# A change to a kernel

A Trainium2 kernel in raw Bass. Each change is traced through the code before it is run; then its result is given, and at the end why.

## The inputs

From the reference program:

~~~python
D_MODEL = 2048
BATCH = 1
SEQ = 256
DEPTH = 2
N_A_LAYERS = DEPTH // 2
N_B_LAYERS = DEPTH - N_A_LAYERS
S5_WIDTH = D_MODEL
S5_GROUP = 16
S5_GROUPS = S5_WIDTH // S5_GROUP
S5_STATE = 64
DT_MIN = 1e-3
DT_MAX = 1e-1
FOX_HEAD_DIM = 128
FOX_HEADS = D_MODEL // FOX_HEAD_DIM
FOX_WIDTH = FOX_HEADS * FOX_HEAD_DIM
Q_BLOCK = 128
RMS_EPS = 1e-6
NEG_INF = -1e30
F32 = jnp.float32
CHUNK = 64
EPS = 1e-6
NEG_INF_2 = -1e30
ROPE_BASE = 10000.0
RET_HEADS = 8
RET_DK = 128
RET_DV = 256
RET_QK_W = RET_HEADS * RET_DK
RET_V_W = RET_HEADS * RET_DV
MLA_HEADS = 16
MLA_Q_RANK = 512
MLA_KV_RANK = 512
MLA_NOPE = 128
MLA_ROPE = 64
MLA_DV = 128
MLA_V_W = MLA_HEADS * MLA_DV
N_BRANCH = 2
IN_SPLITS = (RET_QK_W, RET_QK_W, RET_V_W, RET_V_W, MLA_Q_RANK, MLA_KV_RANK, MLA_ROPE, MLA_V_W, N_BRANCH * D_MODEL)
D_IN = 2 * RET_QK_W + 2 * RET_V_W + MLA_Q_RANK + MLA_KV_RANK + MLA_ROPE + MLA_V_W + N_BRANCH * D_MODEL
_drawn_inputs = setup_inputs
def setup_inputs(seed=0):
    out = dict(first_inputs(seed))
    for name, value in second_inputs(seed + 1).items():
        if name != "x":
            out[name + "_2"] = value
    return out
def setup_inputs(seed=0):
    import zlib
    import numpy as np
    out = dict(_drawn_inputs(seed))
    spreads = {}
    factors = {'s5_a_re': 8.0,
     's5_b_glu': 8.0,
     'kv_norm': 3.648,
     'b_mod_2': 8.0,
     'g_norm_2': 8.0,
     'g_cq_2': 8.0,
     'g_ckv_2': 8.0,
     'w_uq_2': 5.787,
     'g_final_2': 2.82}
    for name, (base, spread) in spreads.items():
        noise = np.random.default_rng([zlib.crc32(name.encode()), seed]).standard_normal(out[name].shape)
        drawn = base * np.exp(spread * noise) if base else spread * noise
        out[name] = __import__('jax').numpy.asarray(drawn.astype(out[name].dtype))
    for name, factor in factors.items():
        out[name] = (out[name] * factor).astype(out[name].dtype)
    return out
~~~

## The kernel

This version passes the check below. Parts that the changes do not touch are left out, as marked.

~~~python
from contextlib import ExitStack
import math
import numpy as np
import concourse.bass as bass
from concourse import mybir
F32 = mybir.dt.float32
F32R = mybir.dt.float32r
I32 = mybir.dt.int32
ALU = mybir.AluOpType
ACT = mybir.ActivationFunctionType
AXX = mybir.AxisListType.X
P = 128
T = 256
D = 2048
KT = D // P
# ... lines 16 to 19 left out
TB = 64
NTB = T // TB
FOX_H, MLA_H, RET_H = 16, 16, 8
FOX_SCALE = 128 ** -0.5
MLA_SCALE = (128 + 64) ** -0.5
HG = 4
MLA_G = MLA_H // HG
BW = 2048
RAW, SPL = 4, 2
# ... lines 29 to 49 left out
JOBS, NBLOCKS = plan()
# ... lines 51 to 53 left out
VECS = ["norm_pre0", "norm_pre1", "norm_post0", "norm_post1", "kv_norm", "s5_d", "b_glu", "g_final",
# ... lines 55 to 87 left out
def hybrid_program(nc, x_t, wstream, modstream, vecs, s5_adt, s5_b, s5_c, fox_bf, positions,
                   eye, rope_inv, rope_swap, masks, decay, out):
    K = 1024
    BASE, TOP = 16512, 229344
    with ExitStack() as ctx:
        used = [BASE]
        def at(name, shape, dt, off):
            assert off + 4 * int(np.prod(shape[1:])) <= TOP, (name, off)
            return nc.alloc_sbuf_tensor_at(name, shape, dt, offset=off)
        def take(nbytes):
            o = used[0]
            used[0] += -(-nbytes // 32) * 32
            assert used[0] <= TOP, used[0]
            return o
# ... lines 102 to 109 left out
        whi = [at(f"whi{i}", [P, BW], F32R, o_hi + i * 8 * K) for i in range(SPL)]
        wlo = [at(f"wlo{i}", [P, BW], F32R, o_lo + i * 8 * K) for i in range(SPL)]
        modw = [at(f"modw{i}", [P, MODW], F32, o_mod + i * 4 * K) for i in range(2)]
        modacc = at("modacc", [P, MODW], F32, o_macc)
        w1, w2, w3 = (at(f"w{i + 1}", [P, KT, T], F32, o_w[i]) for i in range(3))
        stg = at("stg", [P, 2, 4, T], F32, o_stg)
        ident = at("ident", [P, P], F32, take(512))
        part = at("part", [P, P], F32, take(512))
# ... lines 118 to 124 stand in the diff
        gsc = at("gsc", [P, KT], F32, take(64))
        rstd = at("rstd", [P, T], F32, take(K))
        krope = at("krope", [P, T], F32, take(K))
        invf = at("invf", [P, 2], F32, take(32))
# ... lines 129 to 153 left out
        cqr = at("cqr", [P, 4, T], F32, o_cr)
        ckr = at("ckr", [P, 4, T], F32, o_cr + 4 * K)
        cqs = at("cqs", [P, 4, 2, T], F32R, o_h)
# ... lines 157 to 162 left out
        acc = [ctx.enter_context(nc.psum_tensor(f"acc{i}", [P, 512], F32)) for i in range(2)]
        bank = [ctx.enter_context(nc.psum_tensor(f"bank{i}", [P, 512], F32)) for i in range(6)]
# ... lines 165 to 167 left out
        def sem(name):
            if name not in sems:
                sems[name] = ctx.enter_context(nc.semaphore(name))
# ... lines 171 to 180 stand in the diff
            return ap2.rearrange("p (a m) -> p a m", a=1).to_broadcast([ap2.shape[0], n, ap2.shape[1]])
        def over(ap2, n):
            return ap2.rearrange("p (m a) -> p m a", a=1).to_broadcast([ap2.shape[0], ap2.shape[1], n])
        def tile(buf, i):
            if isinstance(i, int):
                return buf[:, i, :]
            return buf[:, bass.ds(i, 1), :].rearrange("p a t -> p (a t)")
# ... lines 188 to 193 left out
        def head_tile(g, t):
            if g % 2 == 0:
                return w1[:, t, :]
            return qkv_b[:, t, :] if t < 12 else w1[:, t + 2, :]
# ... lines 198 to 204 left out
        def blocks_of(eng, key, block, side=None, fresh=False):
            b0, _, nb, _ = JOBS[key]
# ... lines 207 to 223 left out
        def tiles_of(key, j, s):
            b0, t0, nb, per = JOBS[key]
            if per == 1:
                return [(j + t0, s + t0, j, 0)]
            before = sum(per[:s])
            return [(t0 + before + q, t0 + before + q, before + q, q) for q in range(per[s])]
# ... lines 230 to 238 left out
        def positive(j, n):
            return not isinstance(n, int) or n > 0
# ... lines 241 to 306 left out
        def _(act):
            link = linked(act, "act_step")
            def split_hi(n, s):
                slot = s % RAW
                act.wait_ge(raw_loaded[slot], n * 4 + (16 - 4 * slot))
                act.activation(whi[s % SPL][:, :], raw[slot][:, :], ACT.Copy).then_inc(w_hi_done, 1)
            def hi_piece(n, of, q):
                if q == 0:
                    act.wait_ge(raw_loaded[n % RAW], 16 * (n // RAW + 1))
# ... lines 316 to 332 stand in the diff
            def square_tile(name, buf, ready, n0):
                def side(j):
                    act.wait_ge(ready, n0 + j + 1)
                    if j >= 8:
                        act.wait_ge(sq_used, SQ_BEFORE[name] + j - 7)
                    act.activation(stg_tiles[:, j % 8, :], buf[:, j, :], ACT.Square).then_inc(sq_done, 1)
                return side
# ... lines 340 to 358 left out
            def attend_slot(a0, k, heads):
                if k + 1 < heads:
                    i, a = k + 1, a0 + k + 1
                    act.wait_ge(sem("att_max"), a + 1)
                    for n, (lo, hi) in enumerate(((0, 128), (128, 384))):
                        last = act.activation(smx[:, i % 2, lo:hi], smx[:, i % 2, lo:hi], ACT.Exp,
                                              bias=stat[:, i % 2, 2 + n:3 + n], accum_out=stat[:, i % 2, 4 + n:5 + n])
                    last.then_inc(sem("att_exp"), 1)
                if 0 <= k - 1 < heads:
                    i, a = k - 1, a0 + k - 1
                    act.wait_ge(sem("att_turned"), a + 1)
                    if a >= 2:
                        act.wait_ge(sem("att_out"), a - 1)
                    act.activation(ptx[:, i % 2, :], bank[2][:, 0:384], ACT.Copy)
                    act.activation(vtx[:, i % 2, :], bank[3][:, 0:256], ACT.Copy).then_inc(sem("att_copied"), 1)
# ... lines 374 to 387 left out
            for q in range(8):
                act.wait_ge(sem("b_turned"), q + 1)
                r, kt = divmod(q * 4, KT)
                act.activation(bt[r][:, kt:kt + 4, :], bank[q % 4][:, :].rearrange("p (a n) -> p a n", a=4), ACT.Copy
# ... lines 392 to 399 stand in the diff
                if b:
# ... lines 401 to 431 left out
            def glu_side(j):
                if j < 4:
                    if j >= 2:
                        act.wait_ge(sem("z_used"), j - 1)
# ... lines 436 to 445 stand in the diff
                    act.wait_ge(sq_used, SQ_BEFORE["mid"] + g - 1)
                act.wait_ge(sem("residual"), g + 1)
# ... lines 448 to 454 stand in the diff
                if j in (5, 7):
                    kind = (j - 5) // 2
# ... lines 457 to 464 stand in the diff
                    act.wait_ge(sem("forget_in"), 1)
                    link(act.activation(fcum[0:FOX_H, 1, :], fcum[0:FOX_H, 0, :], ACT.Abs))
                    act.activation(fcum[0:FOX_H, 1, :], fcum[0:FOX_H, 1, :], ACT.Exp, scale=-1.0).then_inc(sem("forget_exp"), 1)
# ... lines 468 to 474 stand in the diff
            attend_slot(0, -1, FOX_H)
            def z_gate(g):
                act.wait_ge(acc_summed, JOBS[(None, "foxz")][1] + 4 * g + 4)
                if g:
                    act.wait_ge(sem("silu_used"), g)
                act.activation(zsig[:, :, :], group(w1)(g), ACT.Sigmoid).then_inc(sem("silu_gate"), 1)
            def fox_side(j):
# ... lines 482 to 495 stand in the diff
                if l == 0:
# ... lines 497 to 503 left out
                    act.dma_start(dmat[:, :, :], decay).then_inc(sem("decay_loaded"), 16)
# ... lines 505 to 512 stand in the diff
                        act.wait_ge(sem("ret_turned"), r + 1)
                        if i >= 2:
# ... lines 515 to 521 stand in the diff
                        act.wait_ge(sem("gn_centred"), 4 * l + g + 1)
                        act.activation(stg_half(0), group(w2)(g), ACT.Square).then_inc(sem("gn_squared"), 1)
# ... lines 524 to 526 left out
                    if j % 4 == 2:
                        act.activation(group(w3)(g), group(w3)(g), ACT.Sigmoid).then_inc(sem("ga_gate"), 1)
                    if j == 15:
# ... lines 530 to 536 stand in the diff
                        act.wait_ge(sem("gn_normed"), 4 * l + 4)
# ... lines 538 to 544 stand in the diff
                        act.dma_start(away["gated_retention"], w2[:, :, :]).then_inc(sem("gated_away"), 16)
                    if j == 1:
                        squares(f"cq{l}", lambda g: cqr[:, :, :], lambda g: stg_half(0))
                    if j == 2:
# ... lines 549 to 556 stand in the diff
                    if j == 1:
                        root(f"ckv{l}")
                        split_x(f"ckv{l}", lambda g: ckr[:, :, :], cks, 0)
                    if j % 4 == 3:
                        g = j // 4
                        if g >= 2:
# ... lines 563 to 574 stand in the diff
                for g in range(4):
                    act.wait_ge(sem("att_stored"), a0 + 4 * g + 4)
                    act.activation(xs[:, 4 * g:4 * g + 4, 0, :], group(w2)(g), ACT.Copy).then_inc(x_hi_done, 1)
                def back_side(j):
                    if j < 4:
                        act.activation(group(w3)(j), group(w3)(j), ACT.Sigmoid).then_inc(sem("gb_gate"), 1)
                    if j == 0:
                        act.wait_ge(sem("gated_away"), 16 * (l + 1))
                        act.wait_ge(x_lo_done, SPLIT_BEFORE[f"mlagated{l}"] + 4)
# ... lines 584 to 600 stand in the diff
            link = linked(dve, "dve_step")
            def split_lo(n, s):
                dve.wait_ge(w_hi_done, n + 1)
                dve.tensor_tensor(out=wlo[s % SPL][:, :], in0=raw[s % RAW][:, :], in1=whi[s % SPL][:, :].bitcast(F32),
                                  op=ALU.subtract).then_inc(w_lo_done, 1)
            hi_pieces = [0]
            def lo_piece(n, of, q):
# ... lines 608 to 610 left out
                else:
                    dve.wait_ge(w_hi_done, n + 1)
                c = slice(q * BW // of, (q + 1) * BW // of)
                ins = dve.tensor_tensor(out=wlo[n % SPL][:, c], in0=raw[n % RAW][:, c], in1=whi[n % SPL][:, c].bitcast(F32),
# ... lines 615 to 621 stand in the diff
                    if mod:
                        dve.wait_ge(mod_reduced, 4 * mod)
                    dve.memset(modacc[:, :], 0.0).then_inc(mod_acc, 1)
                def one(j, s):
                    if mod is not None:
                        dve.wait_ge(mod_loaded[s % 2], j * 8 + (8 * (mod * MOD_STEPS - s % 2) + 16))
                        dve.wait_ge(mod_acc, j + (1 + (MOD_STEPS + 1) * mod))
                        dve.scalar_tensor_tensor(out=modacc[:, :], in0=modw[s % 2][:, :],
                                                 scalar=cact[:, bass.ds(j, 1)] if not isinstance(j, int) else cact[:, j:j + 1],
                                                 in1=modacc[:, :], op0=ALU.mult, op1=ALU.add).then_inc(mod_acc, 1)
                    piece, whole = pieces(key, j)
# ... lines 633 to 641 stand in the diff
                if mod is not None:
                    dve.wait_ge(mod_reduced, 4 * (mod + 1))
                    l, c = divmod(mod, MOD_CHUNKS)
                    b = VEC_AT[f"b_mod{l}"] + 8 * c
                    dve.tensor_tensor(out=modv[l][:, 8 * c:8 * c + 8], in0=bank[5][:, 0:8], in1=vec[:, b:b + 8],
                                      op=ALU.add).then_inc(mod_added, 1)
# ... lines 648 to 701 left out
            def rope(u, swapped, x, tmp, kind, n):
                dve.wait_ge(rope_swapped, u + 1)
                src = swapped.rearrange("p (a t) -> p a t", a=n)
                link(tt(tmp, src, bcast(trig[:, kind, 1, :], n), ALU.mult))
                link(tt(x, x, bcast(trig[:, kind, 0, :], n), ALU.mult))
                tt(x, x, tmp, ALU.add).then_inc(rope_done, 1)
            def attend_slot(a0, k, heads, scale, kind, finish):
                if k + 1 < heads:
                    i, a = k + 1, a0 + k + 1
                    dve.wait_ge(sem("att_scores"), a + 1)
                    if a >= 2:
                        dve.wait_ge(sem("att_turned"), a - 1)
                    link(dve.scalar_tensor_tensor(out=smx[:, i % 2, :], in0=bank[i % 2][:, 0:384], scalar=scale,
                                                  in1=mask[:, kind, :], op0=ALU.mult, op1=ALU.add))
                    dve.reduce_max(stat[:, i % 2, 0:1], smx[:, i % 2, 0:128], AXX)
                    link(dve.reduce_max(stat[:, i % 2, 1:2], smx[:, i % 2, 128:384], AXX))
                    dve.tensor_scalar(stat[:, i % 2, 2:4], stat[:, i % 2, 0:2], -1.0, None, ALU.mult).then_inc(sem("att_max"), 1)
                if 0 <= k < heads:
                    i, a = k, a0 + k
                    dve.wait_ge(sem("att_exp"), a + 1)
                    link(dve.reciprocal(stat[:, i % 2, 6:8], stat[:, i % 2, 4:6]))
                    dve.tensor_scalar(smx[:, i % 2, 0:128], smx[:, i % 2, 0:128], stat[:, i % 2, 6:7], None, ALU.mult)
                    dve.tensor_scalar(smx[:, i % 2, 128:384], smx[:, i % 2, 128:384], stat[:, i % 2, 7:8], None, ALU.mult
                                      ).then_inc(sem("att_probs"), 1)
                if 0 <= k - 2 < heads:
                    i, a = k - 2, a0 + k - 2
                    dve.wait_ge(sem("att_out"), a + 1)
                    finish(i, bank[4 + i % 2][:, 0:T]).then_inc(sem("att_stored"), 1)
# ... lines 730 to 774 left out
            tt(cact[:, :], cact[:, :], vec[:, VEC_AT["c"]:VEC_AT["c"] + KT], ALU.mult).then_inc(sem("cact_ready"), 1)
# ... lines 776 to 783 stand in the diff
                scanned = sem("s5_scanned")
# ... lines 785 to 823 left out
            def glu_side(j):
                if j < 4:
                    dve.wait_ge(sem("z_gate"), j + 1)
                    link(tt(stg_half(j), stg_half(j), group(w2)(j), ALU.mult))
                    tt(group(w1)(j), group(w1)(j), stg_half(j), ALU.mult).then_inc(sem("z_used"), 1)
                if j == 4:
# ... lines 830 to 848 stand in the diff
                    link(dve.tensor_copy(angs[0][:, :], posi[:, :]))
                if j in (4, 6):
                    kind = (j - 4) // 2
# ... lines 852 to 863 stand in the diff
                if j == 1:
# ... lines 865 to 867 left out
# ... lines 868 to 874 stand in the diff
                link(tt(gate, gate, z, ALU.mult))
                tt(x, x, gate, ALU.mult).then_inc(sem("silu_used"), 1)
            def fox_slot(k):
                attend_slot(0, k, FOX_H, 1.0, 0, lambda i, o: dve.tensor_copy(w3[:, i, :], o))
            def z_mul(g):
                dve.wait_ge(sem("att_stored"), 4 * g + 4)
                silu_mul(0, g, group(w1)(g), zsig[:, :, :], group(w3)(g))
            def fox_side(j):
                fox_slot(j)
# ... lines 884 to 897 stand in the diff
                silu0 = 4 + 8 * l
                mv = modv[l]
                link(dve.tensor_scalar(gsc[:, :], mv[:, KT:2 * KT], 1.0, None, ALU.add))
# ... lines 901 to 915 stand in the diff
                        r = RET_H * l + i
# ... lines 917 to 922 left out
                        tt(smx[:, i % 2, :], bank[i % 2][:, 0:384], dmat[:, i, :], ALU.mult).then_inc(sem("ret_decayed"), 1)
                        i -= 1
                    elif j < 15:
                        return
                    if i >= 0:
# ... lines 928 to 934 stand in the diff
# ... lines 935 to 940 left out
                    if j % 4 == 1:
                        dve.wait_ge(sem("gn_var"), n)
                        dve.tensor_scalar(vst, bank[1][:, :].rearrange("p (a t) -> p a t", a=2), EPS, None, ALU.add
                                          ).then_inc(sem("gn_eps"), 1)
                    if j % 4 == 2:
                        dve.wait_ge(sem("gn_root"), n)
# ... lines 947 to 961 stand in the diff
                    if j == 2:
                        rope(ROPE_L * l + 8, bank[4][:, 0:T], krope[:, :].rearrange("p (a t) -> p a t", a=1),
                             rstd[:, :].rearrange("p (a t) -> p a t", a=1), 1, 1)
                    if j % 4 == 3:
# ... lines 966 to 994 stand in the diff
                dve.wait_ge(acc_summed, JOBS[(l, "retproj")][1])
                def merge_side(j):
                    if j < 4:
                        dve.wait_ge(sem("gb_gate"), 4 * l + j + 1)
                        tt(group(w1)(j), group(w1)(j), group(w3)(j), ALU.mult).then_inc(sem("mla_weighed"), 1)
# ... lines 1000 to 1002 left out
                    if j >= 8:
                        t = 2 * (j - 8)
                        dve.wait_ge(acc_summed, JOBS[(l, "retproj")][1] + t + 2)
                        two = lambda b: b[:, t:t + 2, :]
                        link(tt(two(w3), two(w3), two(w2), ALU.mult))
                        ins = tt(two(w1), two(w1), two(w3), ALU.add)
                        if j % 2:
# ... lines 1010 to 1016 stand in the diff
                    split_x(f"merged{l}", group(w1), xs, g)
                dve.wait_ge(sem("residual_back"), 16 * (l + 1))
                def residual_side(j):
# ... lines 1020 to 1026 stand in the diff
                last = dve.scalar_tensor_tensor(out=w1[:, i, :], in0=h[:, i, :], scalar=vcol("g_final")(i), in1=rstd[:, :],
# ... lines 1028 to 1030 left out
        def _(pe):
            def project(key, x_split, fresh=None, cols=P, kts=KT, side=None, before_mod=None):
                b0 = JOBS[key][0]
                def one(j, s):
                    pe.wait_ge(w_lo_done, j + (b0 + 1))
                    w = (b0 + s) % SPL
                    for t, par, _, q in tiles_of(key, j, s):
                        if positive(j, t - 1):
                            pe.wait_ge(acc_summed, t - 1)
                        for k in range(kts):
# ... lines 1041 to 1050 stand in the diff
                    mod = MOD_JOBS.index(key)
                    pe.wait_ge(mod_acc, (MOD_STEPS + 1) * (mod + 1))
                    if before_mod:
                        pe.wait_ge(*before_mod)
                    for j in range(MODW // P):
                        for q in range(4):
                            rows = slice(32 * q, 32 * q + 32)
                            mm = pe.matmul(bank[5][rows, j:j + 1], modacc[:, j * P + 32 * q:j * P + 32 * q + 32], ones_1[:, :],
                                           start=True, stop=True)
                            if j == MODW // P - 1:
                                mm.then_inc(mod_reduced, 1)
            def sum_tile(name, j):
                pe.wait_ge(sq_done, SQ_BEFORE[name] + j + 1)
                pe.matmul(bank[0][:, 0:T], part[:, :], stg_tiles[:, j % 8, :], start=(j == 0), stop=(j == KT - 1),
                          skip_group_check=True).then_inc(sq_used, 1)
            def sum_side(name):
                return lambda j: sum_tile(name, j - 1) if j else None
            def rms(name, staging):
                n = NSQUARES[name]
                for g in range(n):
                    pe.wait_ge(sq_done, SQ_BEFORE[name] + g + 1)
                    for k in range(4):
                        mm = pe.matmul(bank[0][:, 0:T], part[:, :], staging(g)[:, k, :],
                                       start=(g == 0 and k == 0), stop=(g == n - 1 and k == 3))
                    mm.then_inc(sq_used, 1)
            def rope(swapped, x, kind):
                pe.matmul(swapped, swaps[:, kind, :], x, start=True, stop=True).then_inc(rope_swapped, 1)
            def attend_slot(a0, k, heads, scores, value):
                if k + 1 < heads:
                    i, a = k + 1, a0 + k + 1
                    if a >= 2:
                        pe.wait_ge(sem("att_max"), a - 1)
                    scores(i, bank[i % 2]).then_inc(sem("att_scores"), 1)
                if 0 <= k - 1 < heads:
                    i, a = k - 1, a0 + k - 1
                    if a:
                        pe.wait_ge(sem("att_copied"), a)
                    for m in range(2):
                        pe.transpose(bank[3][:, m * P:(m + 1) * P], value(i)[:, m * P:(m + 1) * P], ident[:, :])
                    pe.wait_ge(sem("att_probs"), a + 1)
                    for m in range(3):
                        mm = pe.transpose(bank[2][:, m * P:(m + 1) * P], smx[:, i % 2, m * P:(m + 1) * P], ident[:, :])
                    mm.then_inc(sem("att_turned"), 1)
                if 0 <= k - 2 < heads:
                    i, a = k - 2, a0 + k - 2
                    pe.wait_ge(sem("att_copied"), a + 1)
                    if a >= 2:
                        pe.wait_ge(sem("att_stored"), a - 1)
                    o = bank[4 + i % 2]
                    pe.matmul(o[:, 0:T], vtx[:, i % 2, 0:P], ptx[:, i % 2, 0:T], start=True, stop=False, skip_group_check=True)
                    pe.matmul(o[:, P:T], vtx[:, i % 2, P:T], ptx[:, i % 2, T:384], start=False, stop=True,
                              skip_group_check=True).then_inc(sem("att_out"), 1)
# ... lines 1103 to 1152 left out
            sum_tile("post0", KT - 1)
# ... lines 1154 to 1172 left out
            project((None, "foxz"), xs, side=fox_slot, before_mod=(sem("att_stored"), FOX_H - 2))
# ... lines 1174 to 1177 left out
            sum_tile("post1", KT - 1)
            for l in range(2):
# ... lines 1180 to 1231 left out
                project((l, "ga"), xs, side=ret_side, before_mod=(sem("ret_stored"), RET_H * (l + 1)))
# ... lines 1233 to 1258 left out
                a0 = FOX_H + MLA_H * l
                def mla_scores(i, b):
# ... lines 1261 to 1265 left out
                    for n, (lo, w) in enumerate(((0, P), (P, T))):
                        o = b[:, lo:lo + w]
                        pe.matmul(o, head_tile(g, m)[:, n * P:(n + 1) * P], head_tile(g, 6 + m)[:, 0:w], start=True, stop=False)
                        mm = pe.matmul(o, head_tile(g, 4 + m // 2)[half, n * P:(n + 1) * P], krope[half, 0:w], start=False, stop=True)
                    return mm
                mla_slot = lambda k: attend_slot(a0, k, MLA_H, mla_scores, lambda i: head_tile(i // HG, 10 + i % HG))
                for g in range(MLA_G):
                    project((l, f"uq{g}"), cqs, fresh=f"cq{l}" if g == 0 else None, kts=4)
                    def q_rope(j):
                        if j == 0:
                            pe.wait_ge(acc_summed, JOBS[(l, f"uq{g}")][1] + 6)
                            if g:
                                pe.wait_ge(sem("att_stored"), a0 + HG * g - 4)
                            else:
                                pe.wait_ge(mod_added, 10)
                        rope(bank[5][:, j * T:(j + 1) * T], head_tile(g, 4 + j), 1)
                    project((l, f"ukv{g}"), cks, fresh=f"ckv{l}" if g == 0 else None, kts=4, side=q_rope)
                    project((l, f"gb{g}"), xs, side=lambda j: mla_slot(HG * g + j - 1))
                for k in range(MLA_H - 1, MLA_H + 2):
                    mla_slot(k)
                project((l, "mlaproj"), xs, fresh=f"mlagated{l}", before_mod=(sem("att_stored"), a0 + MLA_H))
                project((l, "retproj"), xs, fresh=f"retgated{l}")
                nxt = "pre_l1" if l == 0 else "final"
# ... lines 1289 to 1344 left out
    cols = [col(parts[n]) for n in VECS] + [col(b_mod_2[0]), col(b_mod_2[1])]
# ... lines 1346 to 1363 left out
        rq, rk, rv, rg, cq, ckv, kr, mg, ga, gb = (w[:, cut[i]:cut[i + 1]] for i in range(10))
        stream += [blocks(m) for m in (rq, rk, rv, ga, rg, cq, ckv, np.concatenate([kr, kr], axis=1), mg)]
        uq = w_uq_2[l].reshape(512, MLA_H, 192)
        ukv = w_ukv_2[l].reshape(512, MLA_H, 256)
# ... lines 1368 to 1390 left out
~~~

## The check

Each version is built for the chip and then run in the instruction-level simulator with its race detector on. The run must end, and the outputs must be finite and agree with the reference within bounds. A version can fail by a data race, a semaphore race, a deadlock, NaN or inf, wrong values, a read of memory that it has not written, or a refusal by the build. The simulator fills memory that was never written with NaN and refuses most reads of bytes that still belong to an earlier tile.

## Change 1, to the kernel above

~~~diff
--- before.py
+++ after.py
@@ -118,7 +118,6 @@
         ones_1 = at("ones_1", [P, 1], F32, take(32))
         swaps = at("swaps", [P, 2, P], F32, take(1024))
         trig = at("trig", [P, 2, 2, T], F32, take(4 * K))
-        acctmp = at("acctmp", [P, 2, T], F32, take(2 * K))
         vec = at("vec", [P, NVEC], F32, take(4 * NVEC))
         modv = [at(f"modv{l}", [P, 48], F32, take(192)) for l in range(2)]
         cact = at("cact", [P, KT], F32, take(64))
@@ -171,10 +170,10 @@
             return sems[name]
         raw_loaded = [sem(f"raw_loaded{i}") for i in range(RAW)]
         mod_loaded = [sem(f"mod_loaded{i}") for i in range(2)]
-        (w_hi_done, w_lo_done, acc_done, acc_low_copied, acc_summed, mod_acc, mod_reduced, mod_added,
+        (w_hi_done, w_lo_done, acc_done, acc_summed, mod_acc, mod_reduced, mod_added,
          x_staged, x_hi_done, x_lo_done, sq_done, sq_used, ms_ready, ms_rooted, rstd_ready, params_loaded,
          s5_loaded, rope_swapped, rope_done) = map(sem, (
-             "w_hi_done", "w_lo_done", "acc_done", "acc_low_copied", "acc_summed", "mod_acc", "mod_reduced",
+             "w_hi_done", "w_lo_done", "acc_done", "acc_summed", "mod_acc", "mod_reduced",
              "mod_added", "x_staged", "x_hi_done", "x_lo_done", "sq_done", "sq_used", "ms_ready", "ms_rooted",
              "rstd_ready", "params_loaded", "s5_loaded", "rope_swapped", "rope_done"))
         def bcast(ap2, n):
@@ -316,17 +315,15 @@
                 c = slice(q * BW // of, (q + 1) * BW // of)
                 ins = act.activation(whi[n % SPL][:, c], raw[n % RAW][:, c], ACT.Copy)
                 ins.then_inc(w_hi_done if q == of - 1 else sem("w_hi_piece"), 1)
-            def project(key, side=None):
+            def project(key, dest, rows=P, side=None):
                 b0 = JOBS[key][0]
                 def one(j, s):
                     piece, whole = pieces(key, j)
-                    for t, par, _, q in tiles_of(key, j, s):
+                    for t, par, jt, q in tiles_of(key, j, s):
                         if piece:
                             hi_piece(*piece, q)
                         act.wait_ge(acc_done, t + 1)
-                        if positive(j, t - 1):
-                            act.wait_ge(acc_summed, t - 1)
-                        act.activation(acctmp[:, par % 2, :], acc[par % 2][:, T:2 * T], ACT.Copy).then_inc(acc_low_copied, 1)
+                        act.activation(dest(jt), acc[par % 2][0:rows, 0:T], ACT.Copy).then_inc(acc_summed, 1)
                     if whole and split_ahead(key, j):
                         split_hi(j + (b0 + SPL), b0 + s + SPL)
                 blocks_of(act, key, one, side)
@@ -392,8 +389,8 @@
                                ).then_inc(sem("bt_ready"), 1)
             act.wait_ge(sem("b_turned"), 8)
             split_x("pre0", stg_half, xs, 0)
-            project((None, "u"))
-            project((None, "z"))
+            project((None, "u"), lambda j: tile(w1, j))
+            project((None, "z"), lambda j: tile(w2, j))
             act.wait_ge(acc_done, 32)
             def gelu_act(b):
                 act.wait_ge(sem("s5_out"), 2 * (b + 1))
@@ -436,10 +433,10 @@
                     act.activation(stg_half(j), group(w2)(j), ACT.Sigmoid).then_inc(sem("z_gate"), 1)
                 elif j % 4 == 0:
                     glu_gate(j // 4 - 1)
-            project((None, "glu"), side=glu_side)
+            project((None, "glu"), lambda j: tile(w3, j), side=glu_side)
             glu_gate(3)
             split_x("s5gated", group(w1), xs, JOBS[(None, "s5out")][1])
-            project((None, "s5out"), side=square_tile("post0", w3, acc_summed, JOBS[(None, "s5out")][1]))
+            project((None, "s5out"), lambda j: tile(w3, j), side=square_tile("post0", w3, acc_summed, JOBS[(None, "s5out")][1]))
             root("post0")
             for g in range(4):
                 if g >= 2:
@@ -448,7 +445,7 @@
                 act.activation(stg_half(g), group(h)(g), ACT.Square).then_inc(sq_done, 1)
             root("mid")
             split_x("kv", stg_half, xs, JOBS[(None, "k")][1])
-            project((None, "k"))
+            project((None, "k"), lambda j: tile(w1, j))
             act.wait_ge(x_lo_done, SPLIT_BEFORE["kv"] + 4)
             act.dma_start(posi[:, :], positions).then_inc(sem("positions_loaded"), 16)
             def trig_side(j):
@@ -457,8 +454,8 @@
                     act.wait_ge(sem("trig_arg"), kind + 1)
                     act.activation(trig[:, kind, 0, :], trig[:, kind, 0, :], ACT.Sin)
                     act.activation(trig[:, kind, 1, :], trig[:, kind, 1, :], ACT.Sin).then_inc(sem("trig_ready"), 1)
-            project((None, "v"), side=trig_side)
-            project((None, "f"))
+            project((None, "v"), lambda j: tile(w2, j), side=trig_side)
+            project((None, "f"), lambda j: krope[0:FOX_H, :], rows=FOX_H)
             split_x("pre1", stg_half, xs, JOBS[(None, "q")][1])
             def forget(j):
                 if j == 0:
@@ -468,7 +465,7 @@
                 if j == 1:
                     act.wait_ge(sem("forget_1p"), 1)
                     act.activation(fcum[0:FOX_H, 1, :], fcum[0:FOX_H, 1, :], ACT.Ln).then_inc(sem("forget_ln"), 1)
-            project((None, "q"), side=forget)
+            project((None, "q"), lambda j: tile(w3, j), side=forget)
             act.wait_ge(acc_summed, JOBS[(None, "foxz")][1])
             for g in range(4):
                 act.activation(group(w3)(g), group(w3)(g), ACT.Copy, scale=FOX_SCALE).then_inc(sem("q_scaled"), 1)
@@ -482,14 +479,14 @@
                 attend_slot(0, j, FOX_H)
                 if j in (7, 11, 15):
                     z_gate(j // 4 - 1)
-            project((None, "foxz"), side=fox_side)
+            project((None, "foxz"), lambda j: tile(w1, j), side=fox_side)
             attend_slot(0, FOX_H, FOX_H)
             z_gate(3)
             act.wait_ge(acc_done, JOBS[(None, "foxout")][1])
             for g in range(4):
                 act.wait_ge(sem("silu_used"), g + 1)
                 act.activation(xs[:, 4 * g:4 * g + 4, 0, :], group(w3)(g), ACT.Copy).then_inc(x_hi_done, 1)
-            project((None, "foxout"), side=square_tile("post1", w1, acc_summed, JOBS[(None, "foxout")][1]))
+            project((None, "foxout"), lambda j: tile(w1, j), side=square_tile("post1", w1, acc_summed, JOBS[(None, "foxout")][1]))
             root("post1")
             for l in range(2):
                 silu0, gates0 = 4 + 8 * l, 8 * l
@@ -505,8 +502,9 @@
                 root(f"pre_l{l}")
                 split_x(f"pre_l{l}", stg_half, xs, JOBS[(l, "rq")][1])
                 act.dma_start(away["residual"], h[:, :, :]).then_inc(sem("residual_away"), 16)
-                for n in ("rq", "rk", "rv"):
-                    project((l, n))
+                project((l, "rq"), lambda j: tile(w1, j))
+                project((l, "rk"), lambda j: tile(w1, j + RET_H))
+                project((l, "rv"), lambda j: tile(w2, j))
                 def ret_side(j):
                     if j % 2 == 0:
                         i, r = j // 2, l * RET_H + j // 2
@@ -515,7 +513,7 @@
                             act.wait_ge(sem("ret_out"), r - 1)
                         act.activation(rvt[:, i % 2, :, :], bank[2 + i % 2][:, :].rearrange("p (a e) -> p a e", a=2), ACT.Copy
                                        ).then_inc(sem("ret_values"), 1)
-                project((l, "ga"), side=ret_side)
+                project((l, "ga"), lambda j: tile(w3, j), side=ret_side)
                 def norm_side(j):
                     g = j // 4
                     if j % 4 == 0:
@@ -530,7 +528,7 @@
                         act.wait_ge(sem("ga_gate"), 4 * l + 4)
                         act.dma_start(away["ga_gate"], w3[:, :, :]).then_inc(sem("ga_away"), 16)
                 act.wait_ge(acc_summed, JOBS[(l, "rg")][1])
-                project((l, "rg"), side=norm_side)
+                project((l, "rg"), lambda j: tile(w1, j), side=norm_side)
                 def silu_side(j):
                     if j == 0:
                         act.wait_ge(acc_summed, JOBS[(l, "cq")][1])
@@ -538,7 +536,7 @@
                     if j >= 2:
                         act.wait_ge(sem("silu_used"), silu0 + j - 1)
                     act.activation(stg_half(j), group(w1)(j), ACT.Sigmoid).then_inc(sem("silu_gate"), 1)
-                project((l, "cq"), side=silu_side)
+                project((l, "cq"), lambda j: tile(cqr, j), side=silu_side)
                 def cq_side(j):
                     if j == 0:
                         act.wait_ge(sem("silu_used"), silu0 + 4)
@@ -549,8 +547,8 @@
                         root(f"cq{l}")
                         act.wait_ge(sem("residual_away"), 16 * (l + 1))
                         split_x(f"cq{l}", lambda g: cqr[:, :, :], cqs, 0)
-                project((l, "ckv"), side=cq_side)
-                project((l, "kr"))
+                project((l, "ckv"), lambda j: tile(ckr, j), side=cq_side)
+                project((l, "kr"), lambda j: krope[:, :])
                 def mg_side(j):
                     if j == 0:
                         squares(f"ckv{l}", lambda g: ckr[:, :, :], lambda g: stg_half(0))
@@ -563,12 +561,15 @@
                             act.wait_ge(sem("silu_used"), silu0 + 4 + g - 1)
                         act.wait_ge(acc_summed, JOBS[(l, "mg")][1] + 4 * g + 4)
                         act.activation(stg_half(g), group(w2)(g), ACT.Sigmoid).then_inc(sem("silu_gate"), 1)
-                project((l, "mg"), side=mg_side)
+                act.wait_ge(sem("gated_away"), 16 * (l + 1))
+                project((l, "mg"), lambda j: tile(w2, j), side=mg_side)
                 a0 = FOX_H + MLA_H * l
                 for g in range(MLA_G):
-                    project((l, f"uq{g}"))
-                    project((l, f"ukv{g}"))
-                    project((l, f"gb{g}"), side=lambda j: attend_slot(a0, HG * g + j - 1, MLA_H))
+                    project((l, f"uq{g}"), lambda j: head_tile(g, j))
+                    project((l, f"ukv{g}"), lambda j: head_tile(g, 6 + j))
+                    if g == 0:
+                        act.wait_ge(sem("ga_away"), 16 * (l + 1))
+                    project((l, f"gb{g}"), lambda j: w3[:, HG * g + j, :], side=lambda j: attend_slot(a0, HG * g + j - 1, MLA_H))
                 attend_slot(a0, MLA_H - 1, MLA_H)
                 attend_slot(a0, MLA_H, MLA_H)
                 act.wait_ge(acc_done, JOBS[(l, "mlaproj")][1])
@@ -584,17 +585,17 @@
                         act.dma_start(w2[:, :, :], away["gated_retention"]).then_inc(sem("gated_back"), 16)
                     if j == 1:
                         act.dma_start(h[:, :, :], away["residual"]).then_inc(sem("residual_back"), 16)
-                project((l, "mlaproj"), side=back_side)
+                project((l, "mlaproj"), lambda j: tile(w1, j), side=back_side)
                 act.wait_ge(sem("gated_back"), 16 * (l + 1))
                 split_x(f"retgated{l}", group(w2), xs, JOBS[(l, "retproj")][1])
                 def ga_side(j):
                     if j == 4:
                         act.wait_ge(sem("mla_weighed"), 4 * (l + 1))
                         act.dma_start(w3[:, :, :], away["ga_gate"]).then_inc(sem("ga_back"), 16)
-                project((l, "retproj"), side=ga_side)
+                project((l, "retproj"), lambda j: tile(w2, j), side=ga_side)
                 split_x(f"merged{l}", group(w1), xs, JOBS[(l, "out")][1])
                 nxt = "pre_l1" if l == 0 else "final"
-                project((l, "out"), side=square_tile(nxt, h, sem("h_updated"), KT * l))
+                project((l, "out"), lambda j: tile(w2, j), side=square_tile(nxt, h, sem("h_updated"), KT * l))
             root("final")
         @block.vector
         def _(dve):
@@ -615,7 +616,7 @@
                                         op=ALU.subtract)
                 if q == of - 1:
                     ins.then_inc(w_lo_done, 1)
-            def project(key, dest, rows=P, side=None):
+            def project(key, side=None):
                 b0 = JOBS[key][0]
                 mod = MOD_JOBS.index(key) if key in MOD_JOBS else None
                 if mod is not None:
@@ -633,9 +634,6 @@
                     for t, par, jt, q in tiles_of(key, j, s):
                         if piece:
                             lo_piece(*piece, q)
-                        dve.wait_ge(acc_low_copied, t + 1)
-                        dve.tensor_tensor(out=dest(jt), in0=acc[par % 2][0:rows, 0:T], in1=acctmp[0:rows, par % 2, :],
-                                          op=ALU.add).then_inc(acc_summed, 1)
                     if whole and split_ahead(key, j):
                         split_lo(j + (b0 + SPL), b0 + s + SPL)
                 blocks_of(dve, key, one, side)
@@ -776,8 +774,9 @@
             split_lo(0, 0)
             split_lo(1, 1)
             norm_split("pre0", h, vcol("norm_pre0"))
-            project((None, "u"), lambda j: tile(w1, j))
-            project((None, "z"), lambda j: tile(w2, j))
+            project((None, "u"))
+            project((None, "z"))
+            dve.wait_ge(acc_summed, 32)
             link(dve.memset(state[1][:, :, :, TB - 1], 0.0))
             def scan(b, t0=0, t1=TB):
                 dve.wait_ge(sem("bu_copied"), 16 * (b + 1))
@@ -830,19 +829,19 @@
                     dve.wait_ge(sem("z_used"), 4)
                 if j in (5, 9, 13):
                     glu_mul(j // 4 - 1)
-            project((None, "glu"), lambda j: tile(w3, j), side=glu_side)
+            project((None, "glu"), side=glu_side)
             glu_mul(3)
             for g in range(4):
                 dve.wait_ge(x_staged, STAGED_BEFORE["s5gated"] + g + 1)
                 split_x("s5gated", group(w1), xs, g)
-            project((None, "s5out"), lambda j: tile(w3, j))
+            project((None, "s5out"))
             rms("post0")
             add_normed(w3, vcol("norm_post0"), 0)
             rms("mid")
             norm_split("kv", h, vcol("kv_norm"))
             link(dve.memset(fcum[:, :, :], 0.0))
             link(dve.memset(fcum[0:FOX_H, 3, :], 1.0))
-            project((None, "k"), lambda j: tile(w1, j))
+            project((None, "k"))
             def trig_side(j):
                 if j == 3:
                     dve.wait_ge(sem("positions_loaded"), 16)
@@ -852,12 +851,13 @@
                     link(dve.tensor_scalar(angs[1][:, :], angs[0][:, :], invf[:, kind:kind + 1], None, ALU.mult))
                     link(reduce_angle(trig[:, kind, 1, :], angs[1][:, :], angs[2][:, :], False))
                     reduce_angle(trig[:, kind, 0, :], angs[1][:, :], angs[2][:, :], True).then_inc(sem("trig_arg"), 1)
-            project((None, "v"), lambda j: tile(w2, j), side=trig_side)
+            project((None, "v"), side=trig_side)
             norm_split("pre1", h, vcol("norm_pre1"), stage_only=True)
-            project((None, "f"), lambda j: krope[0:FOX_H, :], rows=FOX_H)
+            project((None, "f"))
             F = [fcum[0:FOX_H, i, :] for i in range(5)]
             def forget(j):
                 if j == 0:
+                    dve.wait_ge(acc_summed, JOBS[(None, "q")][1])
                     dve.tensor_scalar(F[0], krope[0:FOX_H, :], bfv[:, :], None, ALU.add).then_inc(sem("forget_in"), 1)
                     dve.wait_ge(sem("forget_exp"), 1)
                     dve.tensor_scalar(F[1], F[1], 1.0, None, ALU.add).then_inc(sem("forget_1p"), 1)
@@ -868,7 +868,7 @@
                     link(dve.tensor_tensor_scan(out=F[2], data0=F[3], data1=F[0], initial=0.0, op0=ALU.mult, op1=ALU.add))
                     dve.tensor_scalar(F[4], F[2], -1.0, None, ALU.mult).then_inc(sem("cum_ready"), 1)
             norm_split("pre1", h, vcol("norm_pre1"), first=2)
-            project((None, "q"), lambda j: tile(w3, j), side=forget)
+            project((None, "q"), side=forget)
             dve.wait_ge(sem("masks_loaded"), 16)
             def silu_mul(base, g, z, gate, x):
                 dve.wait_ge(sem("silu_gate"), base + g + 1)
@@ -884,14 +884,14 @@
                 if j in (7, 11, 15):
                     z_mul(j // 4 - 1)
             fox_slot(-1)
-            project((None, "foxz"), lambda j: tile(w1, j), side=fox_side)
+            project((None, "foxz"), side=fox_side)
             fox_slot(FOX_H)
             fox_slot(FOX_H + 1)
             z_mul(3)
             for g in range(4):
                 dve.wait_ge(sem("silu_used"), g + 1)
                 split_x("foxgated", group(w3), xs, g)
-            project((None, "foxout"), lambda j: tile(w1, j))
+            project((None, "foxout"))
             rms("post1")
             add_normed(w1, vcol("norm_post1"), 1)
             for l in range(2):
@@ -901,15 +901,15 @@
                 link(tt(gsc[:, :], gsc[:, :], vec[:, VEC_AT[f"g_norm{l}"]:VEC_AT[f"g_norm{l}"] + KT], ALU.mult))
                 rms(f"pre_l{l}")
                 norm_split(f"pre_l{l}", h, lambda i: gsc[:, i:i + 1], shift=lambda i: mv[:, i:i + 1])
-                project((l, "rq"), lambda j: tile(w1, j))
-                project((l, "rk"), lambda j: tile(w1, j + RET_H))
+                project((l, "rq"))
+                project((l, "rk"))
                 def rope_side(j):
                     if j == 1:
                         dve.wait_ge(sem("trig_ready"), 2)
                     if j % 2:
                         u = j // 2
                         rope(ROPE_L * l + u, bank[u % 4][:, :], w1[:, 2 * u:2 * u + 2, :], stg[:, u % 2, 0:2, :], 0, 2)
-                project((l, "rv"), lambda j: tile(w2, j), side=rope_side)
+                project((l, "rv"), side=rope_side)
                 def ret_side(j):
                     i = j // 2
                     if j % 2 == 0:
@@ -928,7 +928,7 @@
                         dve.wait_ge(sem("ret_out"), RET_H * l + i + 1)
                         dve.tensor_copy(w2[:, 2 * i:2 * i + 2, :], bank[4 + i % 2][:, :].rearrange("p (a t) -> p a t", a=2)
                                         ).then_inc(sem("ret_stored"), 1)
-                project((l, "ga"), lambda j: tile(w3, j), side=ret_side)
+                project((l, "ga"), side=ret_side)
                 pair = lambda ap: ap.rearrange("p (a b) t -> p a b t", a=2)
                 vst = stg[:, 1, 0:2, :]
                 def norm_side(j):
@@ -947,15 +947,15 @@
                         link(dve.reciprocal(vst, vst))
                         vb = vst.rearrange("p a (b t) -> p a b t", b=1).to_broadcast([P, 2, 2, T])
                         tt(pair(group(w2)(g)), pair(group(w2)(g)), vb, ALU.mult).then_inc(sem("gn_normed"), 1)
-                project((l, "rg"), lambda j: tile(w1, j), side=norm_side)
+                project((l, "rg"), side=norm_side)
                 dve.wait_ge(sem("gn_normed"), 4 * l + 4)
-                project((l, "cq"), lambda j: tile(cqr, j),
+                project((l, "cq"),
                         side=lambda j: silu_mul(silu0, j, group(w1)(j), stg_half(j), group(w2)(j)))
                 def latent(n, lat, dst):
                     rms(f"{n}{l}")
                     norm_split(f"{n}{l}", lat, vcol(f"g_{n}{l}"), staged=lambda g: lat[:, :, :], dst=dst)
-                project((l, "ckv"), lambda j: tile(ckr, j), side=lambda j: latent("cq", cqr, cqs) if j == 2 else None)
-                project((l, "kr"), lambda j: krope[:, :])
+                project((l, "ckv"), side=lambda j: latent("cq", cqr, cqs) if j == 2 else None)
+                project((l, "kr"))
                 def mg_side(j):
                     if j == 1:
                         latent("ckv", ckr, cks)
@@ -966,29 +966,26 @@
                         g = j // 4
                         dve.wait_ge(sem("silu_gate"), silu0 + 4 + g + 1)
                         tt(group(w2)(g), group(w2)(g), stg_half(g), ALU.mult).then_inc(sem("silu_used"), 1)
-                dve.wait_ge(sem("gated_away"), 16 * (l + 1))
-                project((l, "mg"), lambda j: tile(w2, j), side=mg_side)
+                project((l, "mg"), side=mg_side)
                 dve.wait_ge(sem("silu_used"), silu0 + 8)
                 a0 = FOX_H + MLA_H * l
                 def mla_slot(k):
                     attend_slot(a0, k, MLA_H, MLA_SCALE, 1, lambda i, o: tt(w2[:, i, :], w2[:, i, :], o, ALU.mult))
                 for g in range(MLA_G):
-                    project((l, f"uq{g}"), lambda j: head_tile(g, j))
+                    project((l, f"uq{g}"))
                     def q_rope(j):
                         u = ROPE_L * l + 9 + 2 * g + j
                         dve.wait_ge(rope_done, u)
                         rope(u, bank[5][:, j * T:(j + 1) * T], head_tile(g, 4 + j).rearrange("p (a t) -> p a t", a=1),
                              rstd[:, :].rearrange("p (a t) -> p a t", a=1), 1, 1)
-                    project((l, f"ukv{g}"), lambda j: head_tile(g, 6 + j), side=q_rope)
-                    if g == 0:
-                        dve.wait_ge(sem("ga_away"), 16 * (l + 1))
-                    project((l, f"gb{g}"), lambda j: w3[:, HG * g + j, :], side=lambda j: mla_slot(HG * g + j - 1))
+                    project((l, f"ukv{g}"), side=q_rope)
+                    project((l, f"gb{g}"), side=lambda j: mla_slot(HG * g + j - 1))
                 for k in range(MLA_H - 1, MLA_H + 2):
                     mla_slot(k)
                 dve.wait_ge(sem("att_stored"), a0 + MLA_H)
                 for g in range(4):
                     split_x(f"mlagated{l}", group(w2), xs, g)
-                project((l, "mlaproj"), lambda j: tile(w1, j))
+                project((l, "mlaproj"))
                 dve.wait_ge(sem("gated_back"), 16 * (l + 1))
                 for g in range(4):
                     split_x(f"retgated{l}", group(w2), xs, g)
@@ -1010,7 +1007,7 @@
                             ins.then_inc(x_staged, 1)
                         else:
                             ins.then_inc(sem("merged_half"), 1)
-                project((l, "retproj"), lambda j: tile(w2, j), side=merge_side)
+                project((l, "retproj"), side=merge_side)
                 for g in range(4):
                     dve.wait_ge(sem("merged_half"), 4 * l + g + 1)
                     dve.wait_ge(x_staged, STAGED_BEFORE[f"merged{l}"] + g + 1)
@@ -1020,7 +1017,7 @@
                     dve.wait_ge(acc_summed, JOBS[(l, "out")][1] + j + 1)
                     dve.scalar_tensor_tensor(out=h[:, j, :], in0=w2[:, j, :], scalar=mv[:, 2 * KT + j:2 * KT + j + 1],
                                              in1=h[:, j, :], op0=ALU.mult, op1=ALU.add).then_inc(sem("h_updated"), 1)
-                project((l, "out"), lambda j: tile(w2, j), side=residual_side)
+                project((l, "out"), side=residual_side)
                 dve.wait_ge(sem("h_updated"), KT * (l + 1))
             rms("final")
             for i in range(KT):
@@ -1041,10 +1038,10 @@
                             if fresh and isinstance(j, int) and j == 0 and q == 0 and k % 4 == 0:
                                 pe.wait_ge(x_lo_done, SPLIT_BEFORE[fresh] + k // 4 + 1)
                             c = (q * kts + k) * cols
-                            pe.matmul(acc[par % 2][0:cols, :], whi[w][:, c:c + cols], x_split[:, k, :, :],
-                                      start=(k == 0), stop=False, skip_group_check=True)
-                            mm = pe.matmul(acc[par % 2][0:cols, 0:T], wlo[w][:, c:c + cols], x_split[:, k, 0, :],
-                                           start=False, stop=(k == kts - 1), skip_group_check=True)
+                            a = acc[par % 2][0:cols, 0:T]
+                            pe.matmul(a, whi[w][:, c:c + cols], x_split[:, k, 0, :], start=(k == 0), stop=False)
+                            pe.matmul(a, whi[w][:, c:c + cols], x_split[:, k, 1, :], start=False, stop=False)
+                            mm = pe.matmul(a, wlo[w][:, c:c + cols], x_split[:, k, 0, :], start=False, stop=(k == kts - 1))
                         mm.then_inc(acc_done, 1)
                 blocks_of(pe, key, one, side, fresh)
                 if key in MOD_JOBS:
~~~

### Trace

1. The hunks, in order.
- SBUF `acctmp` and the semaphore `acc_low_copied` are removed.
- ACT `project` gains `dest, rows`, drops its wait on `acc_summed`, copies `acc[par % 2][0:rows, 0:T]` into `dest(jt)` and increments `acc_summed`.
- Every ACT call site receives the destination that DVE had: `w1`, `w2`, `w3`, `krope`, `cqr`, `ckr`, `head_tile`.
- The waits on `gated_away` (before mg) and `ga_away` (before gb0) move from DVE to ACT.
- DVE `project` loses its wait on `acc_low_copied` and its `tensor_tensor` add.
- DVE gains `wait_ge(acc_summed, 32)` after z and a wait on `acc_summed` in `forget(0)`.
- PE issues three matmuls per k into `acc[par % 2][0:cols, 0:T]`, without `skip_group_check`.

2. Accumulation. For tile t, k = 0: whi·xhi with `start=True`, then whi·xlo, then wlo·xhi; only the third matmul of k = kts-1 has `stop=True`. The sum has the same three terms as the old two halves plus the add. One group of 256 fp32 columns fits one bank, opens once and closes once, so the dropped `skip_group_check` meets a plain group. For job f, `rows=FOX_H` copies partitions 0..15.

3. PSUM reuse. PE runs `pe.wait_ge(acc_summed, t - 1)` before tile t. At t = 2 it needs 1, the copy of tile 0, the last reader of `acc[0]`; at t = 31 it needs 30, the copy of tile 29 from `acc[1]`. ACT waits `acc_done, t + 1` before reading. There is still one increment per tile, in tile order, from one engine, so the `JOBS[...][1]` counts hold. The removed ACT wait guarded `acctmp` only.

4. Operands. ACT reads PSUM fp32 and writes SBUF fp32, both legal. The destinations `w1`, `w2`, `w3`, `krope`, `cqr`, `ckr` are declared F32. The declaration of `qkv_b` is left out.

5. What the removed DVE block carried. Each DVE tile waited on `acc_low_copied, t + 1`, which put all later DVE work behind PE's tile t, ACT's copy, and everything those two had waited on. DVE also was the writer of `dest`. Now DVE's loop holds only `w_hi_done`, `w_hi_piece` and `mod_*` waits, and ACT is the writer. Two questions per site: who still reads the old `dest` bytes, and who reads the new ones.

6. Do the weight splits tie DVE to PE? `split_lo(j + (b0 + SPL), ...)` waits `w_hi_done, n + 1`. ACT issues `split_hi` of block j+2 after `act.wait_ge(acc_done, t + 1)` for block j's tiles, so `whi[j % 2]` and `wlo[j % 2]` are free. This covers the `whole` path. In the `piece` path `hi_piece(*piece, q)` stands before `act.wait_ge(acc_done, t + 1)`; which block `pieces` names is left out. Either way the semaphore waited on belongs to the split instruction, and the copy into `dest` has its own semaphore, `acc_summed`.

7. New readers that are closed. After u and z, `acc_summed >= 32` covers tiles 0..31. `forget(0)` waits `JOBS[(None, "q")][1]`, the count through f, before reading `krope`. `residual_side` waits `JOBS[(l, "out")][1] + j + 1`. `mg_side` on DVE follows `silu_gate`, which ACT raises after `acc_summed >= ... + 4 * g + 4`. DVE's `rope` waits `rope_swapped`, and PE's `q_rope` waits `JOBS[(l, f"uq{g}")][1] + 6`. These hold.

8. ACT reading its own copies. `square_tile("post0", w3, acc_summed, ...)` waits `n0 + j + 1` and reads `w3[:, j, :]`. This wait is met only if ACT's copy of tile j is issued before side j. The same held before the change, since DVE's add needed ACT's copy of tile j first, so no new cycle arises. `z_gate`, `silu_side(0)` and the `q_scaled` loop carry `acc_summed` waits. In `back_side`, the Sigmoid on `group(w3)(j)` reads gb tiles that ACT copied many instructions earlier; no `acc_summed` wait is printed on ACT there. The Trainium skill, "VectorE: DVE Perf Modes", warns that a same-engine read after write needs a semaphore. An indirect order exists: the wait on `acc_done` for a later tile follows PE's wait on `acc_summed, t - 1`, which covers gb's copies once mlaproj tile 1 is reached. For j = 0 only the last gb tile is outside, and group 0 is tiles 0..3. Closed.

9. Old readers: mg into `w2`. ACT now waits `gated_away` itself before overwriting `w2`; gb0 into `w3` waits `ga_away`. Both moved with the writer.

10. retproj into `w2`. DVE's `split_x(f"retgated{l}", group(w2), xs, g)` reads `w2`; PE's `fresh` waits take `x_lo_done` up to +4 within tile 0, so copy 0 follows all four splits. Closed.

11. out into `w2`. `merge_side` reads `two(w2)` before `merged` is staged, and the out projection needs those splits, if its call is `fresh`; that call is left out.

12. New reader after mlaproj. ACT now writes `w1` tiles 0..15 in mlaproj. DVE's `merge_side(j)`, j < 4, runs `tt(group(w1)(j), group(w1)(j), group(w3)(j), ALU.mult)`. Before it stands `dve.wait_ge(acc_summed, JOBS[(l, "retproj")][1])`, the count through mlaproj's last tile. Closed.

13. foxz into `w1`. `w1` holds the keys from job k, and foxz overwrites tile j while attention runs as the side work; PE's `scores(i, ...)` for head j is issued at slot j-1. PE's fox score lines are left out. The copy of tile j waits `acc_done` of tile j, a later matmul, and the Trainium skill, "TensorE: Matmul & The Clock Gate", states that matmuls end in program order. Closed for matmul readers.

14. glu into `w3`, rg into `w1`, ga into `w3`, k into `w1`. Earlier DVE reads of these buffers were on the writer's own queue; now they need a path to ACT. For uq/ukv with even g, `head_tile` is `w1[:, t, :]`. At g = 0 the last DVE reads of `w1` are `silu_mul` in cq, and ACT waits `silu_used, silu0 + 4` in `cq_side(0)`: closed. For kr into `krope`: layer 0's DVE rope is followed by PE scores, closed through `acc_done`.

15. The `rstd` scratch. In DVE `mg_side`, j = 1 runs `latent("ckv")`, j = 2 ropes with `rstd` as scratch; both are DVE work, and `rope` waits `rope_swapped`. PE's kr rope line is left out.

16. `bank[5]` and `modacc`. DVE's memset keeps `mod_reduced, 4 * mod`, and the final add keeps `mod_reduced, 4 * (mod + 1)`. Untouched.

17. The `fcum` memsets before job k, the `angs` writes in `trig_side` and the `stg` staging in `norm_split("pre1", ..., stage_only=True)` are DVE writes that used to follow PE's tiles of the previous job. After v, DVE stages into `stg_half` and then `first=2` leads to writes of `xs`; ACT's `split_x("pre1", stg_half, xs, JOBS[(None, "q")][1])` carries the tile count, and DVE's low half follows `x_hi_done`. The bodies and aliases are left out.

18. Weighing. Accumulation, PSUM reuse and counts are sound. Every printed cross-engine access to a moved destination has a wait or a chain through `acc_done`. The residual risk is a DVE access in omitted lines that leaned on the removed `acc_low_copied` wait. The riskiest new access is ACT's overwrite of `w2` in mg while the DMA to `away["gated_retention"]` reads it, closed by `act.wait_ge(sem("gated_away"), 16 * (l + 1))`. The printed lines point to a pass.

Verdict before the run: it passes the check (chance of passing: 50 in 100).

### Result

The version failed with a data race.

~~~text
PsumBankConflict: PSUM bank conflict (core 0): PE WRITE(bank5) and the earlier DVE READ(bank5) both use PSUM bank 7, partitions 0-31, and nothing orders them: the earlier instruction is DVE instruction #1945 and engine PE is only synchronized with DVE instructions through #1944.
Prior Instruction I-7884 : DVE TensorTensor wait:S[rope_swapped]>=10 out=[dt.float32@rstd_76_set:[[256, 128], [1, 256]]] in=[dt.float32@bank5_set:[[512, 128], [1, 256]], dt.float32@trig_70_set+768:[[1024, 128], [1, 256]]] op=AluOpType.mult  update:S[dve_step]++1
Current Instruction I-22543 :  PE Matmult out=[dt.float32@bank5_set+256:[[512, 128], [1, 256]]] in=[dt.float32@w1_62_set+1280:[[4096, 128], [1, 256]], dt.float32@swaps_69_set+128:[[256, 128], [1, 128]]] start_tensor_calc=True stop_tensor_calc=True tile_size=(128, 128) tile_position=(0, 0)  update:S[rope_swapped]++1
~~~

## Trying a fix

DVE's TensorTensor with `rope_swapped>=10` is `rope` for u = 9: layer 0, g = 0, j = 0, reading `bank[5]` columns 0..255. PE's Matmult writes columns 256..511 from `w1` tile 5: `q_rope(1)`, same bank. PE knows DVE only through #1944; the read is #1945. Formerly PE's `acc_summed, t - 1` waits in ukv block 1 counted DVE adds issued after that rope. Moving `then_inc(acc_summed, 1)` to ACT cut this. PE must count DVE's finished ropes: `rope_done` does, with 8 + 1 + 8 = 17 per layer, so rope j needs 17l + 9 + 2g + j. The same slip likely threatens `mla_scores`, which reads the roped tiles; its opening lines are left out, so gb waits for 17l + 11 + 2g.

~~~diff
--- before.py
+++ after.py
@@ -1276,6 +1276,8 @@
                             else:
                                 pe.wait_ge(mod_added, 10)
+                        pe.wait_ge(rope_done, 17 * l + 9 + 2 * g + j)
                         rope(bank[5][:, j * T:(j + 1) * T], head_tile(g, 4 + j), 1)
                     project((l, f"ukv{g}"), cks, fresh=f"ckv{l}" if g == 0 else None, kts=4, side=q_rope)
+                    pe.wait_ge(rope_done, 17 * l + 11 + 2 * g)
                     project((l, f"gb{g}"), xs, side=lambda j: mla_slot(HG * g + j - 1))
                 for k in range(MLA_H - 1, MLA_H + 2):
~~~

`rope_done` rises on the last instruction of DVE's rope, and that instruction follows the bank read through `link`, so both waits order PE behind it. DVE's ropes need only earlier PE swaps and ukv tiles, so no cycle is expected. The count 17 rests on the printed rope calls; an unprinted rope would spoil it. A later omitted line that leaned on DVE's old `acc_summed` may still show a second race. A pass is likelier than not. Chance of passing: 75 in 100.

The patched version passed the check.

The run bears out the missing PE wait on DVE's first rope; the patched version was not run on a chip. The wait on `rope_done` in `q_rope` cures the fault, and the moved copies stay. The gb wait rests on a guess at the omitted lines of `mla_scores`, was never run alone, and holds gb's matmuls until both ropes end, perhaps needlessly.

## Why change 1 failed

The deciding rule comes from the Trainium skill, "PSUM — Partial Sum Buffer": two engines may not use one bank and quadrant at once, even on disjoint columns. Before the change, DVE's own place in the `acc_summed` count kept PE behind the rope; `q_rope` itself had waits only under `if j == 0`.

A chip would be harmed whenever the two overlap: that page reports a collision error and wrong reads (not run).

The trace in hindsight. Step 5 listed only what DVE lost and framed "Two questions per site" about `dest`. It never asked what PE's wait on `acc_summed` implied while DVE raised it. Step 3 checked that wait only for `acc`. Its "guarded `acctmp` only" is false of the removed ACT wait, which also put ACT's later work behind DVE's add of tile t - 2 and the DVE work before that add; this was not the reported fault.

Step 7 visited the site and closed it: "DVE's `rope` waits `rope_swapped`, and PE's `q_rope` waits `JOBS[(l, f"uq{g}")][1] + 6`. These hold." Those waits order the swap's write before DVE's read, and all six uq tiles, the inputs of both sides, before the matmuls; neither orders DVE's j = 0 read before PE's j = 1 write. Running `q_rope` for j = 0, 1 would have shown that j = 1 adds no wait of its own on DVE.

Step 16 called `bank[5]` "Untouched" after checking only its mod use. Step 18 called "PSUM reuse" sound, which step 3 had shown only for `acc`. It placed the residual risk in omitted lines and on the removed `acc_low_copied` wait, but the fault is in printed ones and comes from the moved `acc_summed` increment. Step 14 named glu, rg, ga and k without checking them. The counts in steps 3 and 8 recount correctly.

To carry over. When a semaphore's increment moves to another engine, list what each waiter used to learn about the old engine's earlier work, including PSUM reads in side callbacks. Then check every access by another engine to a PSUM bank that the old engine reads or writes, by bank and quadrant and not by column.
